# Start-up of the kernel: loading, splitting and first use of weight chunk 0 in halves, with finer waits in the opening product

A Trainium2 kernel in raw Bass, reviewed for correctness before it was run.

## The reference

~~~python
import math
import jax, jax.numpy as jnp
from jax import lax
import numpy as np
D_MODEL = 1024
BATCH = 1
SEQ = 512
DEPTH = 2
CHUNK = 64
Q_BLOCK = 128
A_WIDTH = D_MODEL // 2
A_HEADS = 4
A_DK = A_WIDTH // A_HEADS
A_DV = A_WIDTH // A_HEADS
B_WIDTH = D_MODEL - A_WIDTH
B_HEADS = 4
B_HEAD_DIM = B_WIDTH // (2 * B_HEADS)
EVEN_IN = 4 * A_WIDTH + 3 * B_WIDTH
C_HEADS = 16
C_HEAD_DIM = D_MODEL // C_HEADS
ODD_IN = 4 * D_MODEL + C_HEADS
D_FF = -(-8 * D_MODEL // (3 * 256)) * 256
N_EVEN = (DEPTH + 1) // 2
N_ODD = DEPTH // 2
ALPHA = (2 * DEPTH) ** 0.25
BETA = (8 * DEPTH) ** -0.25
MASK_VALUE = -1e30
kernel_name = "hybrid_hgrn2_diffattn_fox_deepnorm"
F32 = jnp.float32
def _layer_norm(x, g, b, eps=1e-5):
    xf = x.astype(F32)
    mu = jnp.mean(xf, axis=-1, keepdims=True)
    var = jnp.mean(jnp.square(xf - mu), axis=-1, keepdims=True)
    return ((xf - mu) * lax.rsqrt(var + eps) * g.astype(F32) + b.astype(F32)).astype(x.dtype)
def _rms_norm(x, g, eps=1e-6):
    xf = x.astype(F32)
    return xf * lax.rsqrt(jnp.mean(xf * xf, axis=-1, keepdims=True) + eps) * g.astype(F32)
def _swiglu(x, w1, w2):
    gate, up = jnp.split(x @ w1, 2, axis=-1)
    return (jax.nn.silu(gate) * up) @ w2
def _hgrn2(q_raw, f_raw, i, lb):
    Bsz, S = q_raw.shape[:2]
    nc = S // CHUNK
    lbh = lb.reshape(A_HEADS, A_DK).astype(F32)
    z = f_raw.astype(F32)
    q = jax.nn.silu(q_raw.astype(F32))
    f = lbh + (1.0 - lbh) * jax.nn.sigmoid(z)
    k = 1.0 - f
    logf = jnp.log(f)
    def to_chunks(t):
        return t.reshape(Bsz, nc, CHUNK, A_HEADS, -1).transpose(1, 0, 3, 2, 4)
    qc, kc, ic, lc = to_chunks(q), to_chunks(k), to_chunks(i.astype(F32)), to_chunks(logf)
    causal = jnp.tril(jnp.ones((CHUNK, CHUNK), bool))[:, :, None]
    def step(state, inp):
        qt, kt, it, lt = inp
        b = jnp.cumsum(lt, axis=2)
        o_inter = jnp.einsum('bhtk,bhkv->bhtv', qt * jnp.exp(b), state)
        rel = b[:, :, :, None, :] - b[:, :, None, :, :]
        decay = jnp.where(causal, jnp.exp(jnp.minimum(rel, 0.0)), 0.0)
        scores = jnp.einsum('bhtk,bhsk,bhtsk->bhts', qt, kt, decay)
        o_intra = jnp.einsum('bhts,bhsv->bhtv', scores, it)
        b_last = b[:, :, -1, :]
        state = jnp.exp(b_last)[..., None] * state + jnp.einsum(
            'bhsk,bhsv->bhkv', kt * jnp.exp(b_last[:, :, None, :] - b), it)
        return state, o_inter + o_intra
    s0 = jnp.zeros((Bsz, A_HEADS, A_DK, A_DV), F32)
    _, o = lax.scan(step, s0, (qc, kc, ic, lc))
    return o.transpose(1, 0, 3, 2, 4).reshape(Bsz, S, A_HEADS, A_DV)
def _diff_attention(q, k, v, lam):
    Bsz, H, _, S, d = q.shape
    scale = d ** -0.5
    k_chunk = jnp.arange(S) // CHUNK
    def block(bi):
        start = bi * Q_BLOCK
        qb = lax.dynamic_slice_in_dim(q, start, Q_BLOCK, axis=3)
        s = jnp.einsum('bhcqd,bhckd->bhcqk', qb, k) * scale
        q_chunk = (start + jnp.arange(Q_BLOCK)) // CHUNK
        mask = k_chunk[None, :] <= q_chunk[:, None]
        p = jax.nn.softmax(jnp.where(mask, s, MASK_VALUE), axis=-1)
        attn = p[:, :, 0] - lam * p[:, :, 1]
        return jnp.einsum('bhqk,bhkv->bhqv', attn, v)
    o = lax.map(block, jnp.arange(S // Q_BLOCK))
    return o.transpose(1, 0, 3, 2, 4).reshape(Bsz, S, H, -1)
def _fox_attention(q, k, v, c):
    Bsz, H, S, d = q.shape
    scale = d ** -0.5
    k_pos = jnp.arange(S)
    def block(bi):
        start = bi * Q_BLOCK
        qb = lax.dynamic_slice_in_dim(q, start, Q_BLOCK, axis=2)
        cb = lax.dynamic_slice_in_dim(c, start, Q_BLOCK, axis=2)
        s = jnp.einsum('bhqd,bhkd->bhqk', qb, k) * scale + (cb[..., :, None] - c[..., None, :])
        q_pos = start + jnp.arange(Q_BLOCK)
        mask = k_pos[None, :] <= q_pos[:, None]
        p = jax.nn.softmax(jnp.where(mask, s, MASK_VALUE), axis=-1)
        return jnp.einsum('bhqk,bhkd->bhqd', p, v)
    o = lax.map(block, jnp.arange(S // Q_BLOCK))
    return o.transpose(1, 0, 3, 2, 4).reshape(Bsz, S, H, d)
def _even_mixer(x, w_in, w_out, lb, lq1, lk1, lq2, lk2, hgrn_g, diff_g, layer_idx):
    Bsz, S, _ = x.shape
    proj = x @ w_in
    cuts = [A_WIDTH, 2 * A_WIDTH, 3 * A_WIDTH, 4 * A_WIDTH,
            4 * A_WIDTH + B_WIDTH, 4 * A_WIDTH + 2 * B_WIDTH]
    a_q, a_f, a_i, a_g, b_q, b_k, b_v = jnp.split(proj, cuts, axis=-1)
    heads_a = lambda t: t.reshape(Bsz, S, A_HEADS, -1)
    o_a = _hgrn2(heads_a(a_q), heads_a(a_f), heads_a(a_i), lb)
    o_a = _rms_norm(o_a, hgrn_g) * jax.nn.silu(heads_a(a_g).astype(F32))
    lam_init = 0.8 - 0.6 * math.exp(-0.3 * layer_idx)
    lam = (jnp.exp(jnp.sum(lq1.astype(F32) * lk1.astype(F32)))
           - jnp.exp(jnp.sum(lq2.astype(F32) * lk2.astype(F32))) + lam_init)
    qd = b_q.reshape(Bsz, S, B_HEADS, 2, B_HEAD_DIM).transpose(0, 2, 3, 1, 4).astype(F32)
    kd = b_k.reshape(Bsz, S, B_HEADS, 2, B_HEAD_DIM).transpose(0, 2, 3, 1, 4).astype(F32)
    vd = b_v.reshape(Bsz, S, B_HEADS, 2 * B_HEAD_DIM).transpose(0, 2, 1, 3).astype(F32)
    o_b = _diff_attention(qd, kd, vd, lam)
    o_b = _rms_norm(o_b, diff_g) * (1.0 - lam_init)
    o = jnp.concatenate([o_a.reshape(Bsz, S, A_WIDTH), o_b.reshape(Bsz, S, B_WIDTH)], axis=-1)
    return o.astype(x.dtype) @ w_out
def _odd_mixer(x, w_in, w_out, b_f, qn_g, kn_g):
    Bsz, S, _ = x.shape
    proj = x @ w_in
    q, k, v, g, f_logit = jnp.split(proj, [D_MODEL, 2 * D_MODEL, 3 * D_MODEL, 4 * D_MODEL], axis=-1)
    heads = lambda t: t.reshape(Bsz, S, C_HEADS, C_HEAD_DIM).transpose(0, 2, 1, 3)
    qh = _rms_norm(heads(q), qn_g)
    kh = _rms_norm(heads(k), kn_g)
    vh = heads(v).astype(F32)
    logf = jax.nn.log_sigmoid(f_logit.astype(F32) + b_f.astype(F32))
    c = jnp.cumsum(logf, axis=1).transpose(0, 2, 1)
    o = _fox_attention(qh, kh, vh, c).reshape(Bsz, S, D_MODEL)
    o = o * jax.nn.sigmoid(g.astype(F32))
    return o.astype(x.dtype) @ w_out
def setup_inputs(seed: int = 0) -> dict:
    key = jax.random.key(seed)
    ks = jax.random.split(key, 21)
    nrm = lambda k, shape, s: jax.random.normal(k, shape, F32) * s
    d_in = D_MODEL ** -0.5
    return {
        "x": nrm(ks[0], (BATCH, SEQ, D_MODEL), 1.0),
        "even_w_in": nrm(ks[1], (N_EVEN, D_MODEL, EVEN_IN), d_in),
        "even_w_out": nrm(ks[2], (N_EVEN, D_MODEL, D_MODEL), d_in * BETA),
        "hgrn_lb_logits": nrm(ks[3], (N_EVEN, A_WIDTH), 0.1),
        "diff_lq1": nrm(ks[4], (N_EVEN, B_HEAD_DIM), 0.1),
        "diff_lk1": nrm(ks[5], (N_EVEN, B_HEAD_DIM), 0.1),
        "diff_lq2": nrm(ks[6], (N_EVEN, B_HEAD_DIM), 0.1),
        "diff_lk2": nrm(ks[7], (N_EVEN, B_HEAD_DIM), 0.1),
        "hgrn_norm_g": 1.0 + nrm(ks[8], (N_EVEN, A_DV), 0.02),
        "diff_norm_g": 1.0 + nrm(ks[9], (N_EVEN, 2 * B_HEAD_DIM), 0.02),
        "fox_w_in": nrm(ks[10], (N_ODD, D_MODEL, ODD_IN), d_in),
        "fox_w_out": nrm(ks[11], (N_ODD, D_MODEL, D_MODEL), d_in * BETA),
        "fox_b_f": 2.0 + nrm(ks[12], (N_ODD, C_HEADS), 0.1),
        "fox_qnorm_g": 1.0 + nrm(ks[13], (N_ODD, C_HEAD_DIM), 0.02),
        "fox_knorm_g": 1.0 + nrm(ks[14], (N_ODD, C_HEAD_DIM), 0.02),
        "ffn_w1": nrm(ks[15], (DEPTH, D_MODEL, 2 * D_FF), d_in),
        "ffn_w2": nrm(ks[16], (DEPTH, D_FF, D_MODEL), D_FF ** -0.5 * BETA),
        "ln1_g": 1.0 + nrm(ks[17], (DEPTH, D_MODEL), 0.02),
        "ln1_b": nrm(ks[18], (DEPTH, D_MODEL), 0.02),
        "ln2_g": 1.0 + nrm(ks[19], (DEPTH, D_MODEL), 0.02),
        "ln2_b": nrm(ks[20], (DEPTH, D_MODEL), 0.02),
    }
def reference(x, even_w_in, even_w_out, hgrn_lb_logits, diff_lq1, diff_lk1, diff_lq2, diff_lk2,
              hgrn_norm_g, diff_norm_g, fox_w_in, fox_w_out, fox_b_f, fox_qnorm_g, fox_knorm_g,
              ffn_w1, ffn_w2, ln1_g, ln1_b, ln2_g, ln2_b):
    lb_soft = jax.nn.softmax(hgrn_lb_logits.astype(F32), axis=0)
    lb_all = jnp.cumsum(lb_soft, axis=0) - lb_soft[0]
    for l in range(DEPTH):
        j = l // 2
        if l % 2 == 0:
            h = _even_mixer(x, even_w_in[j], even_w_out[j], lb_all[j],
                            diff_lq1[j], diff_lk1[j], diff_lq2[j], diff_lk2[j],
                            hgrn_norm_g[j], diff_norm_g[j], l)
        else:
            h = _odd_mixer(x, fox_w_in[j], fox_w_out[j], fox_b_f[j], fox_qnorm_g[j], fox_knorm_g[j])
        x = _layer_norm(ALPHA * x + h, ln1_g[l], ln1_b[l])
        x = _layer_norm(ALPHA * x + _swiglu(x, ffn_w1[l], ffn_w2[l]), ln2_g[l], ln2_b[l])
    return x
_drawn_inputs = setup_inputs
def setup_inputs(seed=0):
    import zlib
    import numpy as np
    out = dict(_drawn_inputs(seed))
    spreads = {}
    factors = {'diff_lq1': 3.054,
     'diff_lk1': 8.0,
     'diff_lq2': 8.0,
     'diff_lk2': 3.491,
     'hgrn_norm_g': 8.0,
     'diff_norm_g': 8.0,
     'fox_b_f': 64.0,
     'fox_qnorm_g': 8.0,
     'fox_knorm_g': 8.0}
    for name, (base, spread) in spreads.items():
        noise = np.random.default_rng([zlib.crc32(name.encode()), seed]).standard_normal(out[name].shape)
        drawn = base * np.exp(spread * noise) if base else spread * noise
        out[name] = __import__('jax').numpy.asarray(drawn.astype(out[name].dtype))
    for name, factor in factors.items():
        out[name] = (out[name] * factor).astype(out[name].dtype)
    return out
~~~

## The kernel before

This version passed the check below.

Parts that the change does not touch are left out, as marked.

~~~python
import math
from contextlib import ExitStack
import concourse.bass as bass
from concourse import mybir
F32 = mybir.dt.float32
F32R = mybir.dt.float32r
BF16 = mybir.dt.bfloat16
U16 = mybir.dt.uint16
ALU = mybir.AluOpType
ACT = mybir.ActivationFunctionType
AX_X = mybir.AxisListType.X
P = 128
D = 1024
TS = 512
NT = TS // P
KD = D // P
DEPTH = 2
AH = 4
FH = 16
HD = 64
CHUNK = 64
D_FF = 2816
NF = D_FF // P
ALPHA = (2 * DEPTH) ** 0.25
LAM_INIT = 0.8 - 0.6 * math.exp(-0.3 * 0)
LEVELS = [64, 32, 16, 8, 4, 2, 1]
SLOT = 2048
RAW = 2
RING = 3
PIECES = 4
FOX_LEAD = [("q", 0), ("k", 0), ("v", 0)]
FOX_PARTS = [[("q", 1), ("k", 1), ("v", 2)], [("q", 2), ("k", 2), ("v", 3)], [("q", 3), ("k", 3), ("g", 0)],
             [("g", 1), ("g", 2), ("g", 3)]]
FOX_ORDER = FOX_LEAD + [x for part in FOX_PARTS for x in part]
PAIRS = FH // 2
PART_UNITS = 2 * NT
TINY = 2.0 ** -64
LN_EXP = "natural_log_exp_and_others"
def weight_chunks(w):
    out = []
    def feature_major(stage, m, n0):
        out.append((stage, [(0, m[:, n0:n0 + 256].rearrange("(k p) n -> p k n", p=P), KD, 256)], KD * 256))
    def token_major(stage, m, n0, k0, nk, width=512):
        src = m[k0 * P:(k0 + nk) * P, n0:n0 + width].rearrange("(k p) n -> p k n", p=P)
        out.append((stage, [(0, src, nk, width)], nk * width))
    def columns(stage, m, n0):
        token_major(stage, m, n0, 0, 4)
        token_major(stage, m, n0, 4, 4)
    def tail(l, mixer_out):
        for half in range(2):
            columns(f"out{l}", mixer_out, half * 512)
        for j in range(NF):
            w1 = w["ffn_w1"][l].rearrange("(k p) n -> p k n", p=P)
            out.append((f"up{l}", [(0, w1[:, :, j * P:(j + 1) * P], KD, P),
                                   (KD * P, w1[:, :, D_FF + j * P:D_FF + (j + 1) * P], KD, P)], SLOT))
        for half in range(2):
            k0 = 0
            for nk in ([2, 4, 4, 4, 4, 4], [4, 4, 4, 4, 4, 2])[half]:
                token_major(f"down{l}", w["ffn_w2"][l], half * 512, k0, nk)
                k0 += nk
    we = w["even_w_in"][0]
    for stage, n0 in (("a_f", 512), ("a_q", 0)):
        for i in range(2):
            feature_major(stage, we, n0 + 256 * i)
    columns("a_i", we, 1024)
    for i in range(2):
        feature_major("b_q", we, 2048 + 256 * i)
        feature_major("b_k", we, 2560 + 256 * i)
        if i == 0:
            columns("b_v", we, 3072)
    for i in range(2):
        feature_major("a_g", we, 1536 + 256 * i)
    tail(0, w["even_w_out"][0])
    wf = w["fox_w_in"][0]
    for name, i in FOX_ORDER:
        n0 = "qkvg".index(name) * D
        if name == "g":
            feature_major(f"fox{name}{i}", wf, n0 + 256 * i)
        elif (name, i) == ("v", 0):
            columns(f"fox{name}{i}", wf, n0)
        else:
            token_major(f"fox{name}{i}", wf, n0 + 256 * i, 0, KD, 256)
        if (name, i) == FOX_ORDER[0]:
            token_major("fox_f", wf, 4 * D, 0, KD, FH)
    tail(1, w["fox_w_out"][0])
    return out
def build(nc, w, out):
    chunks = weight_chunks(w)
    stage_chunks = {}
    for c, (stage, _, _) in enumerate(chunks):
        stage_chunks.setdefault(stage, []).append(c)
    with ExitStack() as ctx:
        top = [-(-nc.sbuf_base // 32) * 32]
        def at(name, shape, dt, offset):
            return nc.alloc_sbuf_tensor_at(name, shape, dt, offset=offset)
        def place(name, free, dt, size):
            t = at(name, [P, *free], dt, top[0])
            n = size
            for f in free:
                n *= f
            top[0] += -(-n // 32) * 32
            return t
        stats = place("stats", [NT, 20], F32, 4)
        gains = place("gains", [12], F32, 4)
        top[0] = -(-top[0] // 512) * 512
        x_res = place("x_res", [NT, D], F32, 4)
        xT_hi = place("xT_hi", [KD, TS], F32R, 4)
        xT_lo = place("xT_lo", [KD, TS], F32R, 4)
        w_raw = [place(f"w_raw{i}", [SLOT], F32, 4) for i in range(RAW)]
        w_hi = [place(f"w_hi{i}", [SLOT], F32R, 4) for i in range(RING)]
        w_lo = [place(f"w_lo{i}", [SLOT], F32R, 4) for i in range(RING)]
        ident = place("ident", [P], F32, 4)
        ident_bf = place("ident_bf", [P], BF16, 2)
# ... lines 114 to 170 left out
        c_rows = at("c_rows", [P, TS], BF16, arena + 4 * e)
        e += TS // 2
        assert e <= 2 * NF * TS, e
        top[0] = arena + 2 * NF * TS * 4
        assert top[0] <= nc.sbuf_top, (top[0], nc.sbuf_top)
        banks = ctx.enter_context(nc.psum_tensor("banks", [P, 8, 512], F32))
        psum = [banks[:, b, :] for b in range(8)]
        def sem(name):
            return ctx.enter_context(nc.semaphore(name))
        w_loaded = [sem(f"w_loaded{i}") for i in range(RAW)]
        hi_ready, lo_ready, w_used = sem("hi_ready"), sem("lo_ready"), sem("w_used")
        consts_in, out_done = sem("consts_in"), sem("out_done")
        rows_in = [sem(f"norm{l}_rows_in") for l in range(DEPTH)]
        x_in = [sem(f"x{t}_in") for t in range(NT)]
        lam_in, ident_in = sem("lam_in"), sem("ident_in")
        bank_full = [sem(f"bank{b}_full") for b in range(8)]
        freed = {"act": [sem(f"bank{b}_read_act") for b in range(8)],
                 "dve": [sem(f"bank{b}_read_dve") for b in range(8)]}
        act_step, dve_step = sem("act_step"), sem("dve_step")
        T_hi, T_lo = sem("T_hi"), sem("T_lo")
        S = {}
        def named(*names):
            for n in names:
                S[n] = sem(n)
        named("norm_done", "o_ready", "oe_normed", "oe_z", "oe_hi", "oe_lo", "od_hi", "od_lo", "var_ready", "root_ready", "silu_done", "h_hi", "h_lo", "h_mul",
              "sig_done", "q_done", "gate_done", "i_done", "bq_done", "bk_done", "bv_done", "ln_arg",
              "ln_done", "decayed", "merge_done", "ms_done", "max_done",
              "exp_done", "mix_done", "pT_done", "lam_arg", "lam_exp", "f_arg", "f_ln", "logf_done",
              "sq_done", "qsum", "qroot", "qn_done", "qk_done", "v_done", "g_done", "act_free",
              "fmax", "fexp", "fnorm", "fpT_a", "fpT_b", "c_split", "c_in", "o_gated", "o_hi", "o_lo")
        chunk_used = {}
        PAIR = {(t, t): t for t in range(NT)} | {(0, 1): 4, (2, 3): 5, (0, 2): 6, (0, 3): 7, (1, 2): 8, (1, 3): 9}
        uses, bank_count, last = {}, [0] * 8, [None] * 8
        read_count = {"act": [0] * 8, "dve": [0] * 8}
        n_masks = 2 + len(LEVELS)
        masks_f32 = bkT[:, :, :].rearrange("p h n -> p (h n)")[:, 0:n_masks * P].rearrange("p (m n) -> p m n", n=P)
        consts = [(masks_f32, w["c_masks"]),
                  (gains[:, 0:1], w["hgrn_norm_g"].rearrange("o d -> d o")),
                  (gains[:, 1:2], w["diff_norm_g"].rearrange("o d -> d o")),
                  (gains[0:HD, 4:5], w["fox_qnorm_g"].rearrange("o d -> d o")),
                  (gains[HD:P, 4:5], w["fox_qnorm_g"].rearrange("o d -> d o")),
                  (gains[0:HD, 5:6], w["fox_knorm_g"].rearrange("o d -> d o")),
                  (gains[HD:P, 5:6], w["fox_knorm_g"].rearrange("o d -> d o")),
                  (gains[0:FH, 6:7], w["fox_b_f"].rearrange("o d -> d o")),
                  (gains[0:FH, 2:4], w["c_ones"][0:FH, :]),
                  ]
        consts += [(gains[:, 8 + h:9 + h], w["hgrn_lb_logits"][:, h * P:(h + 1) * P].rearrange("o d -> d o"))
                   for h in range(AH)]
        lam_loads = [(lam_rows[:, i * HD:(i + 1) * HD], w[n][0:1, :].to_broadcast([P, HD]))
                     for i, n in enumerate(("diff_lq1", "diff_lk1", "diff_lq2", "diff_lk2"))]
        N_CONSTS = len(consts)
# ... lines 222 to 224 left out
        def hi(c, a, n):
            return w_hi[c % RING][:, a:a + n]
        def lo(c, a, n):
            return w_lo[c % RING][:, a:a + n]
# ... lines 229 to 249 left out
        D_UNITS = AH * NT
# ... lines 251 to 265 left out
        DIFF_ROUND = {1: stage_chunks["a_g"][1], 5: stage_chunks["out0"][0], 9: stage_chunks["out0"][1],
# ... lines 267 to 269 left out
        F_UNITS = PAIRS * NT
# ... lines 271 to 279 left out
        SCORE_BANKS = [(5, 6), (5, 7), (6, 7)]
# ... lines 281 to 301 left out
        TURN_LAG = 4
# ... lines 303 to 316 left out
        MM = ("diag", "level", "near", "far")
# ... lines 318 to 346 left out
        def _(pe):
# ... lines 348 to 371 left out
            def products(acc, l_hi, l_lo, r_hi, r_lo, first, final):
                mm(acc, l_hi, r_lo, start=first, stop=False)
                mm(acc, l_lo, r_hi, start=False, stop=False)
                return mm(acc, l_hi, r_hi, start=False, stop=final)
            def weights_in(c):
                pe.wait_ge(hi_ready, c + 1)
                pe.wait_ge(lo_ready, c + 1)
            def feature_chunk(c, reader):
                stage, _, _ = chunks[c]
                weights_in(c)
                for j, key in enumerate(groups_of(c)):
# ... lines 383 to 392 left out
                    yield
            def token_chunk(c, reader, src_hi, src_lo, k_base, first, final, width=512, places=None):
                stage, _, size = chunks[c]
                nk = size // width
# ... lines 397 to 422 left out
            def drain(pieces):
                for _ in pieces:
                    pass
            def turn_tile(tag, t, src, ready, first_bank, rounds=(0, 1)):
                for r in rounds:
                    if r == rounds[0]:
# ... lines 429 to 435 left out
            def wait_tiles(n):
                pe.wait_ge(T_hi, 2 * n)
                pe.wait_ge(T_lo, 2 * n)
            pe.wait_ge(ident_in, 16)
            for t in range(NT):
                turn_tile("x", t, x_res, lambda: pe.wait_ge(x_in[t], 16), 2 * t)
            turned_tiles = [NT]
            def norm_tail(tag, step, src_tiles, lag, early):
                def turn(t):
                    turn_tile(tag, t, x_res, lambda: pe.wait_ge(S["norm_done"], step * NT + t + 1),
                              4 + 2 * (t % 2))
                for t in range(NT):
# ... lines 448 to 457 left out
            def even_out():
# ... lines 459 to 461 left out
                def turn(t):
                    turn_tile("o0", t, o_even, lambda: pe.wait_ge(S["o_ready"], t + 1), 6 + t % 2, (1,))
                def begin(t):
                    open_bank(("out0", 1, "acc", t), 2 + t, "dve")
# ... lines 466 to 478 left out
                for t in range(NT):
                    pe.wait_ge(S["od_hi"], t + 1)
                    pe.wait_ge(S["od_lo"], t + 1)
                    next(rest)
                gemm_banks[0], gid[0] = 4, 2
# ... lines 484 to 497 left out
            def tail_products(name, parts, tag, step, lag, early, acc_open=False, begun={}, places=None):
# ... lines 499 to 528 left out
                norm_tail(tag, step, tile, lag, early)
            def up_product(l, j, half):
                c = chunk_at(f"up{l}", j)
                weights_in(c)
# ... lines 533 to 535 left out
                for part in range(2):
# ... lines 537 to 540 left out
                    for k in range(KD):
                        a = part * KD * P + k * P
                        ins = products(acc, hi(c, a, P), lo(c, a, P), xT_hi[:, k, tok], xT_lo[:, k, tok],
                                       k == 0, k == KD - 1)
                    if half == 1:
                        close_bank(key, ins)
                if half == 1:
                    used_with_bank(c, key)
            def swiglu(l):
# ... lines 550 to 552 left out
                for j, c in enumerate(stage_chunks[f"up{l}"]):
                    if j < 2:
                        continue
                    weights_in(c)
                    for part in range(2):
                        key = (f"up{l}", j, part)
                        acc = open_bank(key, next_gemm_bank(), "act" if part == 0 else "dve")
                        for k in range(KD):
                            a = part * KD * P + k * P
                            ins = products(acc[:, :], hi(c, a, P), lo(c, a, P), xT_hi[:, k, :],
                                           xT_lo[:, k, :], k == 0, k == KD - 1)
                        close_bank(key, ins)
                    used_with_bank(c, key)
                cs = stage_chunks[f"down{l}"]
                k0 = 0
                for i in range(6):
                    pe.wait_ge(S["h_lo"], l * NF + k0 + chunks[cs[i]][2] // 512)
                    drain(token_chunk(cs[i], "dve", hT_hi, hT_lo, k0, i == 0, (f"down{l}", 0) if i == 5 else False))
                    k0 += chunks[cs[i]][2] // 512
                k0 = 0
                for i in range(6, 9):
                    drain(token_chunk(cs[i], "dve", hT_hi, hT_lo, k0, i == 6, False))
                    k0 += chunks[cs[i]][2] // 512
                parts = []
                for i in range(9, 12):
                    parts.append((cs[i], hT_hi, hT_lo, k0))
                    k0 += chunks[cs[i]][2] // 512
                tail_products((f"down{l}", 1), parts, f"n2_{l}", 2 * l + 1, 1,
                              fox_start if l == 0 else None, acc_open=True)
            running = {}
            def fox_start(i):
                c = chunk_at("fox_f")
                if i == 0:
                    wait_tiles(turned_tiles[0] + NT // 2)
                    q0, = stage_chunks["foxq0"]
                    gemm_banks[0] = 2
                    running["foxq0"] = token_chunk(q0, "act", xT_hi, xT_lo, 0, True, True, 256, (0, 1, 5, 6))
                    next(running["foxq0"])
                    next(running["foxq0"])
                    return
                weights_in(c)
                acc = open_bank("fox_f", 4, "dve")
                for half in range(2):
                    if half == 1:
                        wait_tiles(turned_tiles[0] + NT)
                    tok = slice(half * (TS // 2), (half + 1) * (TS // 2))
                    for k in range(KD):
                        ins = products(acc[0:FH, tok], hi(c, k * FH, FH), lo(c, k * FH, FH), xT_hi[:, k, tok],
                                       xT_lo[:, k, tok], k == 0, k == KD - 1)
                close_bank("fox_f", ins)
                used_with_bank(c, "fox_f")
            def opening_chunk(c):
                weights_in(c)
                for part in range(2):
                    wait_tiles(2 * (part + 1))
                    tok = slice(part * (TS // 2), (part + 1) * (TS // 2))
                    for j, key in enumerate(groups_of(c)):
                        if part == 0:
                            open_bank(key, next_gemm_bank(), "act")
                        acc = psum[uses[key][0]][:, tok]
                        for k in range(KD):
                            a = k * 256 + j * P
                            ins = products(acc, hi(c, a, P), lo(c, a, P), xT_hi[:, k, tok], xT_lo[:, k, tok],
                                           k == 0, k == KD - 1)
                        if part == 1:
                            close_bank(key, ins)
                            if j == 1:
                                used_with_bank(c, key)
            opening_chunk(stage_chunks["a_f"][0])
            for c in stage_chunks["a_f"][1:] + stage_chunks["a_q"]:
                drain(feature_chunk(c, "act"))
            def unit_products(u):
                kind, h, n = units[u]
                if kind in MM:
                    acc = open_bank(("unit", u), 4 + nth((*MM, "value"), u) % 4, "dve")
                    pe.wait_ge(S["decayed"], nth(MM, u) + 1)
                k, q = kT[:, h, :], qT[:, h, :]
                if kind == "diag":
                    for t in range(NT):
                        tok = slice(t * P, (t + 1) * P)
                        ins = mm(acc[:, tok], k[:, tok], q[:, tok], start=True, stop=True)
                if kind == "level":
                    z = 2 ** n
                    for t in range(NT):
                        tok = slice(t * P, (t + 1) * P)
                        ins = mm(halves(acc[:, tok], z)[:, :, 1, :], k[:, tok], halves(q[:, tok], z)[:, :, 1, :],
                                 start=True, stop=True)
# ... lines 640 to 659 left out
            for kind, a, b in even_seq:
                if kind == "unit":
                    unit_products(a)
                    continue
                stage = chunks[a][0]
                if stage not in pieces:
                    if stage in ("a_i", "b_v"):
# ... lines 667 to 674 left out
            N = D_UNITS
# ... lines 676 to 679 left out
            def turn_gated(h):
                pe.wait_ge(S["oe_normed"], NT)
                acc = open_bank(("oe", h), uses[("a_g", h)][0], "dve")
                for t in range(NT):
                    ins = nc.tensor.transpose(acc[:, t * P:(t + 1) * P], o_even[:, t, h * P:(h + 1) * P], ident[:, :])
                close_bank(("oe", h), ins)
            for s in range(N + 3):
# ... lines 687 to 725 left out
                if N - 2 <= s < N:
                    if s == N - 2:
                        pe.wait_ge(S["oe_hi"], AH)
                        pe.wait_ge(S["oe_lo"], AH)
                    next(first_out[0])
            even_out()
# ... lines 732 to 768 left out
            def pair_values(u):
# ... lines 770 to 774 left out
                else:
                    bank_count[2] += 1
                    uses[("fv", u)] = (2, bank_count[2], "dve")
                tok = slice(i * P, (i + 1) * P)
                for j in range(i + 1):
                    for m in range(2):
# ... lines 781 to 785 left out
            for i, (piece, s) in enumerate(fox_steps):
                if piece and i >= 2:
                    stage = chunks[piece[0]][0]
                    if stage not in running:
                        if stage == "foxk0":
# ... lines 791 to 796 left out
                            running[stage] = token_chunk(piece[0], "act", xT_hi, xT_lo, 0, True, True, 256)
                    next(running[stage])
                if heads_at(i - TURN_LAG):
                    turn_heads(*heads_at(i - TURN_LAG))
                if s is None:
                    continue
                if F_UNITS - 2 <= s < F_UNITS + 2:
                    if s == F_UNITS - 2:
                        for gen in running.values():
                            drain(gen)
                        pe.wait_ge(S["o_hi"], 4)
                        pe.wait_ge(S["o_lo"], 4)
                    next(first_out[1])
                if s < F_UNITS:
                    pair_scores(s)
                if 2 <= s < F_UNITS + 2:
                    turn_pair(s - 2)
                if s >= 3:
                    pair_values(s - 3)
            gemm_banks[0] = 4
            fox_out()
            swiglu(1)
        @block.sync
        def _(sp):
            def load(c):
                if c >= RAW:
                    sp.wait_ge(lo_ready, c - RAW + 1)
                for off, src, a, b in chunks[c][1]:
                    dst = w_raw[c % RAW][:, off:off + a * b].rearrange("p (a b) -> p a b", a=a)
                    sp.dma_start(dst, src).then_inc(w_loaded[c % RAW], 16)
            sp.dma_start(ident[:, :], w["c_ident"]).then_inc(ident_in, 16)
            x = w["x"][0].rearrange("(t p) d -> p t d", p=P)
            for t in range(NT):
                sp.dma_start(x_res[:, t, :], x[:, t, :]).then_inc(x_in[t], 16)
                if t == 0:
                    load(0)
            load(1)
            for dst, src in consts:
                sp.dma_start(dst, src).then_inc(consts_in, 16)
            for dst, src in lam_loads:
                sp.dma_start(dst, src).then_inc(lam_in, 16)
            def ffn_rows(l):
                sp.wait_ge(*chunk_used[stage_chunks[f"down{l}"][6]])
                for i, name in enumerate(("ln2_g", "ln2_b")):
                    sp.dma_start(rows_ffn[:, i, :], w[name][l:l + 1, :].to_broadcast([P, D])).then_inc(rows_in[l], 16)
            for c in range(2, len(chunks)):
                if c == stage_chunks["down0"][-1] + 1:
                    ffn_rows(0)
                for l in range(DEPTH):
                    if c == chunk_at(("out0", "up1")[l]):
                        if l == 0:
                            sp.wait_ge(S["act_free"], 1)
                            sp.wait_ge(S["ms_done"], AH)
                        else:
                            sp.wait_ge(S["fexp"], F_UNITS)
                        for i, name in enumerate(("ln1_g", "ln1_b")):
                            sp.dma_start(norm_rows[2 * l][:, i, :], w[name][l:l + 1, :].to_broadcast([P, D])
                                         ).then_inc(rows_in[l], 16)
                if c == chunk_at("foxk1"):
                    sp.wait_ge(S["c_split"], 1)
                    for k in range(3):
                        sp.dma_start(c_rows[k * FH:(k + 1) * FH, :], c_parts[0:FH, k, :]).then_inc(S["c_in"], 16)
                load(c)
            ffn_rows(1)
            o = out[0].rearrange("(t p) d -> p t d", p=P)
            for t in range(NT - 1):
                sp.wait_ge(S["norm_done"], 3 * NT + t + 1)
                sp.dma_start(o[:, t, :], x_res[:, t, :]).then_inc(out_done, 16)
            sp.wait_ge(S["norm_done"], 4 * NT)
            sp.dma_start(o[:, NT - 1, 0:D // 2], x_res[:, NT - 1, 0:D // 2]).then_inc(out_done, 16)
            sp.wait_ge(out_done, 16 * (NT + 1))
        @block.gpsimd
        def _(pool):
            for c, (_, _, size) in enumerate(chunks):
                pool.wait_ge(hi_ready, c + 1)
                if c >= RING:
                    pool.wait_ge(*chunk_used[c - RING])
                for a in range(0, size, 512):
                    n = min(512, size - a)
                    behind = lo_behind.get(c, [None] * 4)[a // 512]
                    if behind:
                        pool.wait_ge(S["qn_done"], behind)
                    ins = nc.gpsimd.tensor_tensor(w_lo[c % RING][:, a:a + n], w_raw[c % RAW][:, a:a + n],
                                                  w_hi[c % RING][:, a:a + n].bitcast(F32), ALU.subtract)
                ins.then_inc(lo_ready, 1)
        def reader_of(eng, counts):
            def full(key):
                bank, n, _ = uses[key]
                eng.wait_ge(bank_full[bank], n)
                return psum[bank]
            def chain(ins, s):
                ins.then_inc(s, 1)
                counts[id(s)] = counts.get(id(s), 0) + 1
                eng.wait_ge(s, counts[id(s)])
            return full, chain
        @block.scalar
        def _(act):
            counts = {}
            full, chain = reader_of(act, counts)
            step = lambda ins: chain(ins, act_step)
            release = lambda ins, key: chain(ins, freed["act"][uses[key][0]])
            fn = nc.scalar.activation
            rounded = [0]
            loaded = {0: 0, 1: 0}
            need = []
            for c, (_, loads, _) in enumerate(chunks):
                loaded[c % RAW] += 16 * len(loads)
                need.append(loaded[c % RAW])
            def hi_upto(n):
                while rounded[0] < min(n, len(chunks)):
                    c = rounded[0]
                    act.wait_ge(w_loaded[c % RAW], need[c])
                    if c >= RING:
                        act.wait_ge(*chunk_used[c - RING])
                    size = chunks[c][2]
                    chain(fn(w_hi[c % RING][:, 0:size], w_raw[c % RAW][:, 0:size], ACT.Copy), hi_ready)
                    rounded[0] += 1
            def split_hi(tag, t, rounds=(0, 1)):
                for r in rounds:
                    acc = full((tag, t, r))
                    dst = xT_hi[:, 4 * r:4 * r + 4, t * P:(t + 1) * P]
                    src = acc[:, :].rearrange("p (k n) -> p k n", k=4)
                    if tag == "o0":
                        chain(fn(dst, src, ACT.Copy, scale=gains[:, 1:2]), S["od_hi"])
                    else:
                        chain(fn(dst, src, ACT.Copy), T_hi)
            def root(dst, src, arg_sem, n, done, scale=1.0, bias=0.0):
                act.wait_ge(arg_sem, n)
                step(fn(dst, src, ACT.Ln, scale=scale, bias=bias))
                chain(fn(dst, dst, ACT.Exp, scale=-0.5), done)
            def evac(key, dst, src_fn, func=ACT.Copy, scale=1.0):
                acc = full(key)
                release(fn(dst, src_fn(acc), func, scale=scale), key)
            whole = lambda acc: acc[:, :]
            hi_upto(1)
            for t in range(NT):
                split_hi("x", t)
            hi_upto(3)
            act.wait_ge(S["lam_arg"], 1)
            chain(fn(small[:, 0:2], small[:, 0:2], ACT.Exp), S["lam_exp"])
            chain(fn(small[:, 16:20], small[:, 16:20], ACT.Exp), S["lam_exp"])
            def projected(stage, dst, func):
                for h in range(AH):
                    hi_upto(stage_chunks[stage][h // 2] + 3)
                    evac((stage, h), dst[:, h, :], whole, func)
            projected("a_f", kT, ACT.Sigmoid)
            act.sem_inc(S["sig_done"], 1)
            projected("a_q", qT, ACT.Silu)
            act.sem_inc(S["q_done"], 1)
            nc.scalar.preload_act_table_set(LN_EXP)
            def unit_act(u):
                kind, h, n = units[u]
                if kind == "value":
                    acc = full(("value", h))
                    release(fn(o_even[:, :, h * P:(h + 1) * P], acc[:, :].rearrange("p (t n) -> p t n", t=NT),
                               ACT.Copy), ("value", h))
                    for t in range(NT):
                        chain(fn(junk[:, :], o_even[:, t, h * P:(h + 1) * P], ACT.Square,
                                 accum_out=stats[:, t, h:h + 1]), S["ms_done"] if t == NT - 1 else act_step)
            due = []
            for kind, a, b in even_seq:
# ... lines 958 to 960 left out
                for key in due:
                    dst = {"a_i": iv, "b_v": bv, "b_q": bqT, "b_k": bkT}[key[0]]
                    if key[0] == "b_v" and key[1] == 0:
                        act.wait_ge(S["lam_arg"], 1)
                    release(fn(dst[:, key[1], :], full(key), ACT.Copy, scale=HD ** -0.5 if key[0] == "b_q" else 1.0), key)
                    act.sem_inc(S[{"a_i": "i_done", "b_v": "bv_done", "b_q": "bq_done", "b_k": "bk_done"}[key[0]]], 1)
                due = []
                hi_upto(a + 2 if b < 2 else a + 3) if b == 1 or b == 3 else None
                g = groups_of(a)
                if len(g) == 2:
# ... lines 971 to 973 left out
            for key in due:
                evac(key, bqT[:, key[1], :], whole, ACT.Copy, HD ** -0.5)
                act.sem_inc(S["bq_done"], 1)
            N = D_UNITS
            root(stats[:, :, 8:12], stats[:, :, 0:4], S["ms_done"], AH, S["root_ready"], 1.0 / P, eps_ln[:, 1:2])
            nc.scalar.preload_act_table_set("exp_and_others")
            for s in range(N + 4):
                if 4 <= s < N + 4:
                    u = s - 4
                    acc = full(("diff", u))
                    chain(fn(junk[:, :], acc[:, 0:P], ACT.Square, scale=stats[:, u % NT, 13:14],
                             accum_out=stats[:, u % NT, u // NT:u // NT + 1]), S["ms_done"])
                key = keys_at(s - 1)
# ... lines 987 to 990 left out
                if h is not None:
                    chain(fn(a_gate[:, h, :], full(("a_g", h))[:, :], ACT.Tanh, scale=0.5), S["gate_done"])
                h = gate_of(s, 3)
                if h is not None:
                    act.wait_ge(S["oe_z"], h + 1)
                    chain(fn(o_hi_e[:, h, :], a_gate[:, h, :], ACT.Copy), S["oe_hi"])
                if s < N:
# ... lines 998 to 1052 left out
            def swiglu_act(l):
                for j, c in enumerate(stage_chunks[f"up{l}"]):
# ... lines 1055 to 1059 left out
                    if j >= 1:
                        act.wait_ge(S["h_mul"], l * NF + j)
                        chain(fn(hT_hi[:, j - 1, :], h_buf(j - 1), ACT.Copy), S["h_hi"])
                act.wait_ge(S["h_mul"], l * NF + NF)
                chain(fn(hT_hi[:, NF - 1, :], h_buf(NF - 1), ACT.Copy), S["h_hi"])
                cs = stage_chunks[f"down{l}"]
# ... lines 1066 to 1068 left out
            swiglu_act(0)
            def out_hi(f, tok=slice(0, TS), n=0):
                act.wait_ge(S["o_gated"], f + n + 1)
                dst = o_hi4[:, f, tok] if f < 4 else xT_hi[:, f, tok]
# ... lines 1073 to 1159 left out
            o = out[0].rearrange("(t p) d -> p t d", p=P)
            act.wait_ge(S["norm_done"], 4 * NT + 1)
            nc.scalar.dma_start(o[:, NT - 1, D // 2:D], x_res[:, NT - 1, D // 2:D]).then_inc(out_done, 16)
        @block.vector
        def _(dve):
# ... lines 1165 to 1171 left out
            def split_lo(tag, t, rounds=(0, 1)):
                for r in rounds:
                    split[0] += 1
                    acc = full((tag, t, r))
                    dve.wait_ge(T_hi, split[0])
                    tok = slice(t * P, (t + 1) * P)
                    dst = xT_lo[:, 4 * r:4 * r + 4, tok]
# ... lines 1179 to 1182 left out
            def split_mixed(t):
                acc = full(("o0", t, 1))
                dve.wait_ge(S["od_hi"], t + 1)
                tok = slice(t * P, (t + 1) * P)
                ins = stt(xT_lo[:, 4:8, tok], acc[:, :].rearrange("p (k n) -> p k n", k=4), gains[:, 1:2],
# ... lines 1188 to 1286 left out
            def head_roots(n):
                total, r, tmp = stats[:, :, 0:4], stats[:, :, 8:12], stats[:, :, 16:20]
                dve.wait_ge(S["root_ready"], n)
                step(stt(tmp, r, -0.5 / P, r, ALU.mult, ALU.mult))
                step(stt(tmp, total, P * 1e-6, tmp, ALU.add, ALU.mult))
# ... lines 1292 to 1295 left out
            U = len(units)
# ... lines 1297 to 1302 left out
            N = D_UNITS
            for s in range(N + 4):
# ... lines 1305 to 1340 left out
                if h is not None:
                    dve.wait_ge(S["oe_hi"], h + 1)
                    chain(tt(o_lo_e[:, h, :], a_gate[:, h, :], o_hi_e[:, h, :].bitcast(F32), ALU.subtract),
                          S["oe_lo"])
# ... lines 1345 to 1350 left out
            for t in range(NT):
                norm_heads(t, 1, S["o_ready"])
            def add_left(key, t, half):
                xs = x_res[:, t, half * 512:(half + 1) * 512]
                release(stt(xs, xs, ALPHA, full(key)[:, :], ALU.mult, ALU.add), key)
# ... lines 1356 to 1386 left out
            def swiglu_dve(l):
                for j in range(NF):
                    dve.wait_ge(S["silu_done"], l * NF + j + 1)
                    if j >= 2:
                        dve.wait_ge(S["h_hi"], l * NF + j - 1)
                    acc = full((f"up{l}", j, 1))
                    release(tt(h_buf(j), silu_buf(j), acc[:, :], ALU.mult), (f"up{l}", j, 1))
# ... lines 1394 to 1400 left out
            def lo_h(l, j):
                dve.wait_ge(S["h_hi"], l * NF + j + 1)
                chain(tt(hT_lo[:, j, :], h_buf(j), hT_hi[:, j, :].bitcast(F32), ALU.subtract), S["h_lo"])
            mixer_tail(0)
# ... lines 1405 to 1410 left out
            def fox_heads(part, j, t, n):
# ... lines 1412 to 1419 left out
                chain(tt(qn[:, n % 3, :].rearrange("p (h d) -> p h d", h=4),
                         q_raw[:, n % 2, :].rearrange("p (h d) -> p h d", h=4),
                         m[:, 1, :].unsqueeze(2).to_broadcast([P, 4, HD]), ALU.mult), S["qn_done"])
            def out_gate(f, src, tok=slice(0, TS)):
                dve.wait_ge(S["g_done"], f + 1)
                return stt(oT[:, f, tok], gT[:, f % 2, tok], 1.0, src, ALU.add, ALU.mult)
            def out_lo(f, tok=slice(0, TS), n=0):
                dve.wait_ge(S["o_hi"], f + n + 1)
                high = o_hi4[:, f, tok] if f < 4 else xT_hi[:, f, tok]
# ... lines 1429 to 1508 left out
_INS = ["x", "even_w_in", "even_w_out", "hgrn_lb_logits", "diff_lq1", "diff_lk1", "diff_lq2", "diff_lk2",
# ... lines 1510 to 1533 left out
def kernel(**inputs):
# ... lines 1535 to 1540 left out
    for name, a in [(n, inputs[n]) for n in _INS] + list(_constants().items()):
        a = _np.ascontiguousarray(a)
        arrays[f"in_{name}_dram"] = a
        args[name] = nc.dram_tensor(f"in_{name}_dram", a.shape, _mybir.dt.from_np(a.dtype),
                                    kind="ExternalInput").ap()
    out = nc.dram_tensor("out_0_dram", (1, TS, D), F32, kind="ExternalOutput").ap()
# ... lines 1547 to 1550 left out
~~~

## The change

The change shortens the time before the first matmuls of the `a_f` projection. Chunk 0 is loaded as two half-K DMAs interleaved with the `x` tiles. ScalarE rounds each half as it lands, and GpSimd publishes the low parts in 512-column pieces through `first_lo`. The opening product waits only for the tile rounds and weight pieces its next k steps need, instead of two whole tiles and the whole chunk.

~~~diff
--- before.py
+++ after.py
@@ -82,8 +82,10 @@
             token_major(f"fox{name}{i}", wf, n0 + 256 * i, 0, KD, 256)
         if (name, i) == FOX_ORDER[0]:
             token_major("fox_f", wf, 4 * D, 0, KD, FH)
     tail(1, w["fox_w_out"][0])
+    stage, ((_, src, _, width),), size = out[0]
+    out[0] = (stage, [(0, src[:, 0:KD // 2, :], KD // 2, width), (SLOT // 2, src[:, KD // 2:KD, :], KD // 2, width)], size)
     return out
 def build(nc, w, out):
     chunks = weight_chunks(w)
     stage_chunks = {}
@@ -191,9 +193,9 @@
         S = {}
         def named(*names):
             for n in names:
                 S[n] = sem(n)
-        named("norm_done", "o_ready", "oe_normed", "oe_z", "oe_hi", "oe_lo", "od_hi", "od_lo", "var_ready", "root_ready", "silu_done", "h_hi", "h_lo", "h_mul",
+        named("norm_done", "o_ready", "first_hi", "first_lo", "oe_normed", "oe_z", "oe_hi", "oe_lo", "od_hi", "od_lo", "var_ready", "root_ready", "silu_done", "h_hi", "h_lo", "h_mul",
               "sig_done", "q_done", "gate_done", "i_done", "bq_done", "bk_done", "bv_done", "ln_arg",
               "ln_done", "decayed", "merge_done", "ms_done", "max_done",
               "exp_done", "mix_done", "pT_done", "lam_arg", "lam_exp", "f_arg", "f_ln", "logf_done",
               "sq_done", "qsum", "qroot", "qn_done", "qk_done", "v_done", "g_done", "act_free",
@@ -601,17 +603,22 @@
                                        xT_lo[:, k, tok], k == 0, k == KD - 1)
                 close_bank("fox_f", ins)
                 used_with_bank(c, "fox_f")
             def opening_chunk(c):
-                weights_in(c)
                 for part in range(2):
-                    wait_tiles(2 * (part + 1))
                     tok = slice(part * (TS // 2), (part + 1) * (TS // 2))
                     for j, key in enumerate(groups_of(c)):
                         if part == 0:
                             open_bank(key, next_gemm_bank(), "act")
                         acc = psum[uses[key][0]][:, tok]
                         for k in range(KD):
+                            if j == 0 and k % 4 == 0:
+                                pe.wait_ge(T_hi, 4 * part + 3 + k // 4)
+                                pe.wait_ge(T_lo, 4 * part + 3 + k // 4)
+                            if part == 0 and j == 0 and k in (0, 2, 4):
+                                pe.wait_ge(S["first_lo"], k // 2 + 1)
+                            if part == 0 and j == 0 and k == 6:
+                                weights_in(c)
                             a = k * 256 + j * P
                             ins = products(acc, hi(c, a, P), lo(c, a, P), xT_hi[:, k, tok], xT_lo[:, k, tok],
                                            k == 0, k == KD - 1)
                         if part == 1:
@@ -817,20 +824,20 @@
             fox_out()
             swiglu(1)
         @block.sync
         def _(sp):
-            def load(c):
+            def load(c, which=slice(None)):
                 if c >= RAW:
                     sp.wait_ge(lo_ready, c - RAW + 1)
-                for off, src, a, b in chunks[c][1]:
+                for off, src, a, b in chunks[c][1][which]:
                     dst = w_raw[c % RAW][:, off:off + a * b].rearrange("p (a b) -> p a b", a=a)
                     sp.dma_start(dst, src).then_inc(w_loaded[c % RAW], 16)
             sp.dma_start(ident[:, :], w["c_ident"]).then_inc(ident_in, 16)
             x = w["x"][0].rearrange("(t p) d -> p t d", p=P)
             for t in range(NT):
+                if t < 2:
+                    load(0, slice(t, t + 1))
                 sp.dma_start(x_res[:, t, :], x[:, t, :]).then_inc(x_in[t], 16)
-                if t == 0:
-                    load(0)
             load(1)
             for dst, src in consts:
                 sp.dma_start(dst, src).then_inc(consts_in, 16)
             for dst, src in lam_loads:
@@ -867,18 +874,25 @@
             sp.wait_ge(out_done, 16 * (NT + 1))
         @block.gpsimd
         def _(pool):
             for c, (_, _, size) in enumerate(chunks):
-                pool.wait_ge(hi_ready, c + 1)
+                if c > 0:
+                    pool.wait_ge(hi_ready, c + 1)
                 if c >= RING:
                     pool.wait_ge(*chunk_used[c - RING])
                 for a in range(0, size, 512):
                     n = min(512, size - a)
                     behind = lo_behind.get(c, [None] * 4)[a // 512]
                     if behind:
                         pool.wait_ge(S["qn_done"], behind)
+                    if c == 0 and a == 0:
+                        pool.wait_ge(S["first_hi"], 1)
+                    if c == 0 and a == size // 2:
+                        pool.wait_ge(hi_ready, 1)
                     ins = nc.gpsimd.tensor_tensor(w_lo[c % RING][:, a:a + n], w_raw[c % RAW][:, a:a + n],
                                                   w_hi[c % RING][:, a:a + n].bitcast(F32), ALU.subtract)
+                    if c == 0 and a + n < size:
+                        ins.then_inc(S["first_lo"], 1)
                 ins.then_inc(lo_ready, 1)
         def reader_of(eng, counts):
             def full(key):
                 bank, n, _ = uses[key]
@@ -927,10 +941,16 @@
             def evac(key, dst, src_fn, func=ACT.Copy, scale=1.0):
                 acc = full(key)
                 release(fn(dst, src_fn(acc), func, scale=scale), key)
             whole = lambda acc: acc[:, :]
-            hi_upto(1)
-            for t in range(NT):
+            half = SLOT // 2
+            act.wait_ge(w_loaded[0], 16)
+            chain(fn(w_hi[0][:, 0:half], w_raw[0][:, 0:half], ACT.Copy), S["first_hi"])
+            split_hi("x", 0)
+            act.wait_ge(w_loaded[0], 32)
+            chain(fn(w_hi[0][:, half:SLOT], w_raw[0][:, half:SLOT], ACT.Copy), hi_ready)
+            rounded[0] = 1
+            for t in range(1, NT):
                 split_hi("x", t)
             hi_upto(3)
             act.wait_ge(S["lam_arg"], 1)
             chain(fn(small[:, 0:2], small[:, 0:2], ACT.Exp), S["lam_exp"])
~~~

## The check

The check is the build for the chip, then a run in the instruction-level simulator with its race detector on. The run must end, and the outputs must be finite and agree with the reference within bounds. The ways it can end:

A. it passes
B. a data race: two accesses to the same memory (SBUF, PSUM or DRAM) that nothing orders, a PSUM bank conflict among them
C. a semaphore race: a wait that different increments can meet, or an increment or clear that is not ordered with a wait and can change what the wait sees
D. deadlock or hang: instructions wait on each other for ever, whether the build finds the cycle, the simulator stops, or the run times out
E. NaN or inf turns up in an output or on the way
F. wrong values: finite, but they differ from the reference by more than the check allows
G. a read of memory that was never written or still holds another tile's data, or an access out of bounds
H. the build refuses the kernel: no space, an operand or instruction that the hardware rules do not allow, or a check of the builder such as low-precision accumulation
I. the chip stops the program with an error

## The review, before the run

**Chunk 0 load, `w_loaded[0]` (least trusted).**
- SP issues `load(0, slice(0, 1))`, the `x` tile 0 DMA, then `load(0, slice(1, 2))`. SP waits on nothing between them.
- Both halves run `.then_inc(w_loaded[c % RAW], 16)` with c = 0, so two DMAs are in flight on one semaphore.
- ScalarE then does `act.wait_ge(w_loaded[0], 16)` and reads `w_raw[0][:, 0:half]`. The final value is 32, so 16 is a partial count.
- By the Trainium skill's DMA page, a DMA's 16 is the sum of increments from engines that finish independently, and two in-flight DMAs on one semaphore can fill each other's count. Nine increments from the first half plus seven from the second meet this wait while part of columns 0:1024 is still unwritten.
- Sharing the SP queue does not help. The same page says completion is not FIFO per issuing engine.
- No other line closes this. `first_hi`, the GpSimd subtraction and `first_lo` all derive from this wait.
- The old code never did this in the lines shown. `hi_upto` waits for `need[c]`, the full total, and the next user of the slot (chunk 2) is held by `lo_ready`. Each `x` tile has its own `x{t}_in`. The two-part `up` chunks wait for both loads.
- The second wait, `act.wait_ge(w_loaded[0], 32)`, is exact. A separate semaphore for the first half would cure the first one.

**Counts after chunk 0.** `chunks[0][1]` now has two loads, so `need[0]` is 32 and chunk 2 needs 48, matching the increments. `rounded[0] = 1` and the chained `hi_ready` keep `counts` consistent. Safe.

**`first_hi` / `first_lo`.**
- GpSimd runs a = 0, 512, 1024, 1536. It waits on `first_hi` at 0 and on `hi_ready` at 1024, which is `size // 2`.
- The first three pieces raise `first_lo` to 3 and the last raises `lo_ready`.
- PE waits for 1, 2, 3 at k = 0, 2, 4 and calls `weights_in(c)` at k = 6. Each k takes 256 columns, so each pair of k steps is exactly one piece.
- The high parts are ordered through GpSimd: k 0–3 behind `first_hi`, k 4–5 behind `hi_ready`. j = 1 and part 1 follow in PE order. Safe.

**`T_hi` / `T_lo`.** Rounds land as t0r0, t0r1, t1r0, t1r1, so part 0 needs 3 for k 0–3 and 4 for k 4–7. `4 * part + 3 + k // 4` gives 3, 4 and then 7, 8. Safe.

**PSUM banks.** `open_bank` now precedes the tile waits, but the first matmul still follows `T_hi`/`T_lo` >= 3 and the second group follows >= 4. The `x` transposes put tile t in banks 2t and 2t + 1, so the first banks are already read. The body of `open_bank` is not shown. Accumulation flags are unchanged.

**Reuse of `w_raw[0]`, `w_hi[0]`, `w_lo[0]`.** Chunk 2's load waits on `lo_ready` >= 1, raised by the last piece, which follows `hi_ready`. Chunk 3 waits on `chunk_used[0]`, still set at part 1, j = 1. Safe.

**Deadlock.** SP's early loads wait on nothing. PE transposes all four tiles before the opening chunk. ScalarE's first round needs only a DMA, and GpSimd needs only ScalarE. No cycle.

**Shapes.** `src[:, 0:KD // 2, :]` at offset 0 and the rest at `SLOT // 2` = 4 × 256 rebuild the same layout. Dtypes and arithmetic are unchanged. Two extra semaphores fit: 98 in all against the 256 on the core, of which some are reserved.

**Chances.** A 12%, B 8%, C 74%, D 1%, E 1%, F 1%, G 1%, H 1%, I 1%.

Forecast: C

## The result

The version failed with a semaphore race.

~~~text
SemaphoreRace: Activation (I-8966) waits for semaphore $100 w_loaded0 >= 16, which can be met by SP (I-7992) (incremented it to 16) and also by SP (I-7994) (incremented it to 32): on hardware the wait may pass after either.
~~~

## The repair

A later version passed the same check. Against the failing version:

~~~diff
--- before.py
+++ after.py
@@ -188,19 +188,19 @@
         bank_full = [sem(f"bank{b}_full") for b in range(8)]
         freed = {"act": [sem(f"bank{b}_read_act") for b in range(8)],
                  "dve": [sem(f"bank{b}_read_dve") for b in range(8)]}
         act_step, dve_step = sem("act_step"), sem("dve_step")
         T_hi, T_lo = sem("T_hi"), sem("T_lo")
         S = {}
         def named(*names):
             for n in names:
                 S[n] = sem(n)
-        named("norm_done", "o_ready", "first_hi", "first_lo", "oe_normed", "oe_z", "oe_hi", "oe_lo", "od_hi", "od_lo", "var_ready", "root_ready", "silu_done", "h_hi", "h_lo", "h_mul",
+        named("norm_done", "o_ready", "first_in", "first_hi", "first_lo", "oe_normed", "oe_z", "oe_hi", "oe_lo", "od_hi", "od_lo", "var_ready", "root_ready", "silu_done", "h_hi", "h_lo", "h_mul",
               "sig_done", "q_done", "gate_done", "i_done", "bq_done", "bk_done", "bv_done", "ln_arg",
               "ln_done", "decayed", "merge_done", "ms_done", "max_done",
               "exp_done", "mix_done", "pT_done", "lam_arg", "lam_exp", "f_arg", "f_ln", "logf_done",
               "sq_done", "qsum", "qroot", "qn_done", "qk_done", "v_done", "g_done", "act_free",
               "fmax", "fexp", "fnorm", "fpT_a", "fpT_b", "c_split", "c_in", "o_gated", "o_hi", "o_lo")
         chunk_used = {}
         PAIR = {(t, t): t for t in range(NT)} | {(0, 1): 4, (2, 3): 5, (0, 2): 6, (0, 3): 7, (1, 2): 8, (1, 3): 9}
         uses, bank_count, last = {}, [0] * 8, [None] * 8
         read_count = {"act": [0] * 8, "dve": [0] * 8}
@@ -824,19 +824,20 @@
             fox_out()
             swiglu(1)
         @block.sync
         def _(sp):
             def load(c, which=slice(None)):
                 if c >= RAW:
                     sp.wait_ge(lo_ready, c - RAW + 1)
                 for off, src, a, b in chunks[c][1][which]:
                     dst = w_raw[c % RAW][:, off:off + a * b].rearrange("p (a b) -> p a b", a=a)
-                    sp.dma_start(dst, src).then_inc(w_loaded[c % RAW], 16)
+                    first = c == 0 and off == 0
+                    sp.dma_start(dst, src).then_inc(S["first_in"] if first else w_loaded[c % RAW], 16)
             sp.dma_start(ident[:, :], w["c_ident"]).then_inc(ident_in, 16)
             x = w["x"][0].rearrange("(t p) d -> p t d", p=P)
             for t in range(NT):
                 if t < 2:
                     load(0, slice(t, t + 1))
                 sp.dma_start(x_res[:, t, :], x[:, t, :]).then_inc(x_in[t], 16)
             load(1)
             for dst, src in consts:
                 sp.dma_start(dst, src).then_inc(consts_in, 16)
@@ -908,19 +909,19 @@
             counts = {}
             full, chain = reader_of(act, counts)
             step = lambda ins: chain(ins, act_step)
             release = lambda ins, key: chain(ins, freed["act"][uses[key][0]])
             fn = nc.scalar.activation
             rounded = [0]
             loaded = {0: 0, 1: 0}
             need = []
             for c, (_, loads, _) in enumerate(chunks):
-                loaded[c % RAW] += 16 * len(loads)
+                loaded[c % RAW] += 16 * (len(loads) if c else 1)
                 need.append(loaded[c % RAW])
             def hi_upto(n):
                 while rounded[0] < min(n, len(chunks)):
                     c = rounded[0]
                     act.wait_ge(w_loaded[c % RAW], need[c])
                     if c >= RING:
                         act.wait_ge(*chunk_used[c - RING])
                     size = chunks[c][2]
                     chain(fn(w_hi[c % RING][:, 0:size], w_raw[c % RAW][:, 0:size], ACT.Copy), hi_ready)
@@ -937,22 +938,22 @@
             def root(dst, src, arg_sem, n, done, scale=1.0, bias=0.0):
                 act.wait_ge(arg_sem, n)
                 step(fn(dst, src, ACT.Ln, scale=scale, bias=bias))
                 chain(fn(dst, dst, ACT.Exp, scale=-0.5), done)
             def evac(key, dst, src_fn, func=ACT.Copy, scale=1.0):
                 acc = full(key)
                 release(fn(dst, src_fn(acc), func, scale=scale), key)
             whole = lambda acc: acc[:, :]
             half = SLOT // 2
-            act.wait_ge(w_loaded[0], 16)
+            act.wait_ge(S["first_in"], 16)
             chain(fn(w_hi[0][:, 0:half], w_raw[0][:, 0:half], ACT.Copy), S["first_hi"])
             split_hi("x", 0)
-            act.wait_ge(w_loaded[0], 32)
+            act.wait_ge(w_loaded[0], 16)
             chain(fn(w_hi[0][:, half:SLOT], w_raw[0][:, half:SLOT], ACT.Copy), hi_ready)
             rounded[0] = 1
             for t in range(1, NT):
                 split_hi("x", t)
             hi_upto(3)
             act.wait_ge(S["lam_arg"], 1)
             chain(fn(small[:, 0:2], small[:, 0:2], ACT.Exp), S["lam_exp"])
             chain(fn(small[:, 16:20], small[:, 16:20], ACT.Exp), S["lam_exp"])
             def projected(stage, dst, func):
~~~

## Which parts matter

Each of these was run through the same check:

- only the part of the repair at lines 197 to 197 (from `named("norm_done", "o_ready", "first_hi", "first_lo", "oe_normed", "oe`) of the failing version: failed with a semaphore race, as before
- only the part of the repair at lines 917 to 917 (from `loaded[c % RAW] += 16 * len(loads)`) of the failing version: failed with a semaphore race, as before
- the repair without its part at lines 833 to 833 (from `sp.dma_start(dst, src).then_inc(w_loaded[c % RAW], 16)`) of the failing version: deadlocked ("DeadlockException: Deadlock detected! / simulate(): machine quiescent with 19 timeline(s) still parked — deadlock: /   core 0 I-11427: parked on SemWait { wait: SyncWait { sync_type: semaphore, id: 141, ant_name: Some("T_hi"), wait_mode: sem_ge_imm, wait_value: Some(1), wait_reg: None }, receive_overhead_ns: 7 }")
- the repair without its part at lines 917 to 917 (from `loaded[c % RAW] += 16 * len(loads)`) of the failing version: deadlocked ("DeadlockException: Deadlock detected! / simulate(): machine quiescent with 16 timeline(s) still parked — deadlock: /   core 0 I-11506: parked on SemWait { wait: SyncWait { sync_type: semaphore, id: 177, ant_name: Some("lam_exp"), wait_mode: sem_ge_imm, wait_value: Some(2), wait_reg: None }, receive_overhead_ns: 7 }")
- the repair without its part at lines 946 to 949 (from `act.wait_ge(w_loaded[0], 16)`) of the failing version: deadlocked ("DeadlockException: Deadlock detected! / simulate(): machine quiescent with 17 timeline(s) still parked — deadlock: /   core 0 I-11437: parked on SemWait { wait: SyncWait { sync_type: semaphore, id: 141, ant_name: Some("T_hi"), wait_mode: sem_ge_imm, wait_value: Some(3), wait_reg: None }, receive_overhead_ns: 7 }")

## Why

**The fault.** Chunk 0 now has two loads, and both increment one semaphore: `sp.dma_start(dst, src).then_inc(w_loaded[c % RAW], 16)`. On SP the order is the `ident` DMA, `load(0, slice(0, 1))`, the `x` tile 0 DMA, then `load(0, slice(1, 2))`. SP waits on nothing between the two halves, because the only wait in `load` applies to `c >= RAW`.

ScalarE waits for a partial count, `act.wait_ge(w_loaded[0], 16)`, and then rounds `w_raw[0][:, 0:half]`. The two loads bring the semaphore to 16 and then 32. The second increment is not ordered after the wait, so either load can meet it.

The tool says exactly this: the wait `w_loaded0 >= 16` "can be met by SP (I-7992) (incremented it to 16) and also by SP (I-7994) (incremented it to 32)". By the code, these are the two halves of chunk 0. No other ScalarE wait on this semaphore asks for 16: the next asks for 32, and chunk 2 needs 48.

**What the repair does.** The first half gets its own semaphore, `first_in`, and ScalarE waits for 16 on it. The second half is then the only early increment of `w_loaded[0]`, and ScalarE waits for 16 there. The next increment of `w_loaded[0]` is chunk 2's load. SP holds that load with `lo_ready` >= 1, which follows chunk 0's last GpSimd piece, which follows `hi_ready` >= 1, which follows this wait. Each of these two waits now has one DMA that can meet it, so this is a cure and not a silenced check.

**What the part runs show.**
- Line 197 alone only adds the name `first_in`, and the race stays. Line 917 alone only changes the totals, and the race stays.
- Without line 833 nothing increments `first_in`. ScalarE's first wait comes before `split_hi("x", 0)`, so `T_hi` stays 0. The run deadlocked with a waiter on `T_hi` for 1; the first `split_lo` on the Vector engine asks for that value.
- Without line 917, `need[2]` stays 48, while chunk 0's second half and chunk 2 deliver 16 + 16 = 32. Chunk 4's load needs chunk 2's low part first. ScalarE's `hi_upto(3)` stands before its `lam_exp` instructions, so it is stuck before them. The deadlock names a waiter on `lam_exp` for 2.
- Without lines 946 to 949, the old waits for 16 and 32 remain on `w_loaded[0]`. The second half supplies 16, and chunk 2's load waits on `lo_ready`, which stands behind the wait for 32. `split_hi("x", 0)` has raised `T_hi` to 2, and the deadlock names a waiter for 3.

So the new semaphore on the DMA removes the shared count, and the changed waits and totals keep the new counts reachable. Line 197 is needed because `S["first_in"]` must exist; the repair without it was not run.

**Lines the repair leaves alone.** The `first_hi`, `first_lo`, `T_hi` and `T_lo` waits, the split of chunk 0 in `weight_chunks`, and the new place of chunk 0's loads among the `x` tile DMAs are unchanged by the repair, and the repaired version passed with them.

**Not settled.** The runs do not show whether the simulated values would have been right. Holding the second load until ScalarE has passed the first wait should also order the two, but it would give up the overlap; not run.

## On a chip

It could do harm on a chip: the Trainium skill's DMA page says that two DMAs in flight on one semaphore can fill each other's count, and reports stale partitions on trn2 from it. Here ScalarE could then round bytes of `w_raw[0]` columns 0 to 1023 that have not landed. No chip run is shown, so how often it would happen is open.

## The review in hindsight

The review was right, and the deciding step was to set the wait for 16 against a final total of 32 with both halves in flight: "The final value is 32, so 16 is a partial count." It then closed the escape that both DMAs share the SP queue, and saw that `first_hi`, the GpSimd subtraction and `first_lo` derive from this wait.

Its suggested cure was too short: "A separate semaphore for the first half would cure the first one." It rightly called the wait for 32 exact in the code as it stood, but did not say that this wait must drop to 16 and that `need` must lose 16 once the first half moves away. The runs without those parts of the repair deadlocked. The line `loaded[c % RAW] += 16 * len(loads)`, which the review had used to get `need[0]` = 32, shows the second dependence.

## What to carry to other kernels

When one load is split so that its first part can be used early, look for a wait on less than the total of a semaphore that several DMAs in flight increment. Give each part that is waited for separately its own semaphore; issuing both from one queue does not order their completion. When increments move to a new semaphore, recount every later wait and running total on the old one, since the two forms of this repair that left an old count standing deadlocked.
